# A change to a kernel

A Trainium2 kernel in raw Bass. Each change is traced through the code before it is run; then its result is given, and at the end why.

## The inputs

From the reference program:

~~~python
D_MODEL = 1024
BATCH = 1
SEQ = 256
DEPTH = 1
GRID_W = 64
N_META = 16
EPS = 1e-6
NA_HEADS = 8
NA_HEAD_DIM = 64
NA_WIDTH = NA_HEADS * NA_HEAD_DIM
NA_WIN_H = 8
NA_WIN_W = 16
HG_HEADS = 4
HG_DK = 128
HG_DV = 128
HG_KDIM = HG_HEADS * HG_DK
HG_VDIM = HG_HEADS * HG_DV
HG_CHUNK = 16
D_FF = 4 * D_MODEL
IN_SPLIT = (NA_WIDTH, NA_WIDTH, NA_WIDTH,
            HG_KDIM, HG_KDIM, HG_KDIM, HG_VDIM, HG_VDIM,
            D_MODEL, D_MODEL)
IN_COLS = sum(IN_SPLIT)
DEPTH_2 = 2
CHUNK = 64
POOL_WINDOWS = (2, 4, 8, 16)
POOL_GROUP = D_MODEL // 4
POOL_WIDTH = 4 * POOL_GROUP
SGU_LEN = 128
SGU_HEAD_DIM = 128
SGU_WIDTH = D_MODEL
SGU_HEADS = SGU_WIDTH // SGU_HEAD_DIM
GLA_HEADS = 4
GLA_KW = D_MODEL // 2
GLA_VW = D_MODEL
GLA_DK = GLA_KW // GLA_HEADS
GLA_DV = GLA_VW // GLA_HEADS
GLA_RANK = 16
GLA_TAU = 16.0
SB_HEAD_DIM = 128
SB_WIDTH = D_MODEL
SB_HEADS = SB_WIDTH // SB_HEAD_DIM
SB_QBLOCK = 128
EVEN_IN = sum(EVEN_SIZES)
ODD_IN = sum(ODD_SIZES)
N_ODD = DEPTH_2 // 2
def setup_inputs(seed=0):
    out = dict(first_inputs(seed))
    for name, value in second_inputs(seed + 1).items():
        if name != "x":
            out[name + "_2"] = value
    return out
def setup_inputs(seed=0):
    import zlib
    import numpy as np
    out = dict(_drawn_inputs(seed))
    spreads = {}
    factors = {'hg_norm': 3.026,
     'na_rpb': 6.484,
     'hg_lb_logits': 3.232,
     'pool_scale_2': 4.539,
     'sgu_norm_g_2': 8.0,
     'sgu_b_2': 3.517,
     'gla_gate_b_2': 7.006,
     'gla_norm_g_2': 8.0}
    for name, (base, spread) in spreads.items():
        noise = np.random.default_rng([zlib.crc32(name.encode()), seed]).standard_normal(out[name].shape)
        drawn = base * np.exp(spread * noise) if base else spread * noise
        out[name] = __import__('jax').numpy.asarray(drawn.astype(out[name].dtype))
    for name, factor in factors.items():
        out[name] = (out[name] * factor).astype(out[name].dtype)
    return out
~~~

## The kernel

This version passes the check below. Parts that the changes do not touch are left out, as marked.

~~~python
from contextlib import ExitStack
import numpy as np
import concourse.bass as bass
from concourse import mybir
F32 = mybir.dt.float32
F32R = mybir.dt.float32r
U8 = mybir.dt.uint8
ALU = mybir.AluOpType
ACT = mybir.ActivationFunctionType
AX = mybir.AxisListType
EPS = 1e-6
NRAW = 6
# ... lines 13 to 114 left out
    def up(self, name, *events):
        key = SHARE.get(name, name)
        assert self.by.setdefault(key, self.owner) == self.owner, name
        self.n[key] = self.last[name] = self.n.get(key, 0) + 1
        for ev in events:
            assert not self.known or self.value[name, ev] == self.n[key], (name, ev)
            self.value[name, ev] = self.n[key]
        return self.of(name), 1
    def at(self, name, event):
        return self.of(name), self.value[name, event] if self.known else self.value.get((name, event), 1)
# ... lines 125 to 128 left out
class Idle:
    def does(self, *a, **k):
        return self
    wait_ge = then_inc = dma_start = matmul = transpose = activation = copy = mul = preload_act_table_set = does
    copy_predicated = memset = reciprocal = scalar_tensor_tensor = tensor_copy = does
    tensor_reduce = tensor_scalar = tensor_tensor = tensor_tensor_scan = does
class Engine:
    def __init__(self, real):
        self.real, self.reached = real, {}
    def wait_ge(self, sem, value):
        if self.reached.get(sem.name, 0) < value:
            self.reached[sem.name] = value
            self.real.wait_ge(sem, value)
    def dma_start(self, *a, **k):
        return self.real.dma_start(*a, **k)
    def matmul(self, *a, **k):
        return self.real.matmul(*a, **k)
    def transpose(self, *a, **k):
        return self.real.transpose(*a, **k)
    def activation(self, *a, **k):
        return self.real.activation(*a, **k)
    def copy(self, *a, **k):
        return self.real.copy(*a, **k)
# ... lines 152 to 163 left out
    def tensor_copy(self, *a, **k):
        return self.real.tensor_copy(*a, **k)
# ... lines 166 to 169 left out
    def tensor_tensor(self, *a, **k):
        return self.real.tensor_tensor(*a, **k)
    def tensor_tensor_scan(self, *a, **k):
        return self.real.tensor_tensor_scan(*a, **k)
class Walk:
    def __init__(self, unit_of, feed, between):
        self.unit_of, self.feed, self.between = unit_of, feed, between
        self.side, self.steps, self.left = [], 1, set()
# ... lines 178 to 190 left out
    def tiles(self, label, name, c0, c1, start, unit, leave, k0=0, nk=8, width=256, t0=0):
# ... lines 192 to 204 left out
    def rows(self, label, name, c0, c1, start, unit, leave):
# ... lines 206 to 221 left out
        self.items, self.n, self.units = items, 0, 0
# ... lines 223 to 230 left out
    runs = list(runs)
# ... lines 232 to 241 left out
def build(nc, ws, par, cst, msk, xt, xk, biasd, negwd, late, bsd, wtd, crd, out):
    items = plan()
# ... lines 244 to 246 left out
    with ExitStack() as ctx:
        def sbt(stack, name, shape, dt=F32):
            return stack.enter_context(nc.sbuf_tensor(name, shape, dt))
        def sem(name):
            return ctx.enter_context(nc.semaphore(name))
        c = Counts(sem)
        up, at, now = c.up, c.at, c.now
# ... lines 254 to 260 left out
        rsB = sbt(ctx, "rsB", [128, 272])
# ... lines 262 to 272 left out
        sq2 = sbt(ctx, "sq2", [128, 272])
        sqp = sbt(ctx, "sqp", [128, 48])
        sq3 = sbt(ctx, "sq3", [128, 272])
        sq = [sq0, sq1, sq2, sq3]
        vt = [sbt(ctx, f"vt{i}", [128, 272]) for i in range(3)]
# ... lines 278 to 284 stand in the diff
        pxu.close()
        ph1 = ExitStack()
        ff = sbt(ph1, "ff", [128, 4, 256])
# ... lines 288 to 295 left out
        pna = ExitStack()
        bp = sbt(pna, "bp", [128, 32])
        bias = sbt(pna, "bias", [128, 8, 416])
        negw = sbt(pna, "negw", [128, 416])
        rsK = sbt(pna, "rsK", [128, 288])
        phk = ExitStack()
        hK = sbt(phk, "hK", [128, 8, 272])
        phk.close()
        qT = sbt(pna, "qT", [128, 4, 2, 128])
# ... lines 305 to 312 stand in the diff
        pna.close()
        phg = ExitStack()
        SF = [sbt(phg, f"SF{i}", [128, 2, 256]) for i in range(2)]
# ... lines 316 to 341 left out
        B0, B1, F0, F1 = (B0h, B0l), (B1h, B1l), (F0h, F0l), (F1h, F1l)
# ... lines 343 to 345 left out
        shc = sbt(ph2, "shc", [128, 9])
# ... lines 347 to 368 left out
        pgl = ExitStack()
        gq = sbt(pgl, "gq", [128, 4, 256])
        gk = sbt(pgl, "gk", [128, 4, 256])
        gv = sbt(pgl, "gv", [128, 2, 1024])
        KI = sbt(pgl, "KI", [128, 4, 256])
# ... lines 374 to 380 stand in the diff
        dl = sbt(pgl, "dl", [128, 4, 4])
        oG = [flat(z[:, 2 * i:2 * i + 2, :]) for z in (A2, A3) for i in range(2)]
        pgl.close()
# ... lines 384 to 395 left out
        def bk(*key):
            return banks[bank_of[key]] if c.known or key in bank_of else banks[0]
        AT_ONCE = ("even", "odd")
        ALONE = ("k", "oo2", "zf", "a", "qk", "glr")
# ... lines 400 to 419 left out
        one = {n: sem("l_" + n) for n in ("cst", "par", "crow", "bias", "negw", "h", "msk", "wT", "bS", "late", "w0", "out")}
# ... lines 421 to 450 left out
        def scores(b, hh):
# ... lines 452 to 466 left out
        def sync_program(e):
            c.start("sp")
            e.dma_start(P[:, :], par).then_inc(one["par"], 16)
            for n in range(3):
                e.dma_start(hK[:, 2 * n:2 * n + 2, :], xk[:, 2 * n:2 * n + 2, :]).then_inc(x_sem[n], 16)
                if n == 0:
                    e.dma_start(slot(0)[:, 0:512], ws[0][:, 0:512]).then_inc(one["w0"], 16)
                    e.dma_start(slot(0)[:, 512:1024], ws[0][:, 512:1024]).then_inc(raw_sem[0], 16)
            for i in range(1, len(items)):
                if i == 2:
                    e.dma_start(hK[:, 6:8, :], xk[:, 6:8, :]).then_inc(x_sem[3], 16)
                if i == 4:
                    e.dma_start(C[:, :], cst).then_inc(one["cst"], 16)
                if i == mats[even0 + AHEAD] + NRAW:
                    e.wait_ge(*at("x2_low", 7))
                    e.wait_ge(*at("x2_high", 7))
                    e.dma_start(wT[:, :, :], wtd).then_inc(one["wT"], 16)
                    e.dma_start(bS[:, :, :], bsd).then_inc(one["bS"], 16)
                if i >= NRAW:
                    if items[i - NRAW][0] == "m":
                        e.wait_ge(*low_at(mats.index(i - NRAW)))
                    else:
                        e.wait_ge(*at("ada", i - NRAW))
                        if i - NRAW == last_ada:
                            e.dma_start(crow[:, :], late).then_inc(one["late"], 16)
                e.dma_start(slot(i), ws[i]).then_inc(raw_sem[i % NRAW], 16)
            for g in range(4):
                e.wait_ge(*at("out", g))
                e.dma_start(out[:, 2 * g:2 * g + 2, :], wide(gc, g)).then_inc(one["out"], 16)
            e.wait_ge(one["out"], 64)
        def tensor_program(e):
# ... lines 498 to 503 left out
            class Banks:
                def __init__(self, base):
                    self.base, self.freed, self.i = base, [()] * 4, 0
                def take(self, *key):
                    while self.freed[self.i % 4] is None:
                        self.i += 1
                    n = self.i % 4
                    self.i += 1
                    for event in self.freed[n]:
                        e.wait_ge(*at(*event))
                    self.freed[n] = None
                    bank_of[key] = self.base + n
                    return banks[self.base + n]
                def give(self, key, *events):
                    self.freed[bank_of[key] - self.base] = events
# ... lines 519 to 537 left out
            def t_tiles(label, name, c0, c1, X, ready, freed, k0=0, nk=8, n0=0, n1=256, width=256, xk=0, t0=0,
# ... lines 539 to 545 left out
                def unit(j, q, kn, tiles):
# ... lines 547 to 550 left out
                    hi, lo = (x.rearrange("p (k n) -> p k n", n=width) for x in half(j))
# ... lines 552 to 574 left out
            def t_pairs(label, name, c0, c1, X, ready, freed, ring, k0=0, t0=0, group=None, nk=8, n0=0, xk=0):
# ... lines 576 to 581 left out
                def unit(j, q, kn, tiles):
                    e.wait_ge(*low_at(j))
                    hi, lo = (x.rearrange("p (k n) -> p k n", n=256) for x in half(j))
# ... lines 585 to 597 left out
            def t_rows(label, name, c0, c1, X, ready, freed, tokens):
# ... lines 599 to 601 left out
                def unit(j, q, kn, width, col):
                    e.wait_ge(*low_at(j))
                    hi, lo = (x.rearrange("p (k n) -> p k n", n=width) for x in half(j))
# ... lines 605 to 624 left out
            def square_sum(site, k, *freed):
# ... lines 626 to 628 left out
                e.wait_ge(one["cst"], 16)
# ... lines 630 to 650 left out
            def mean_squares():
                units.append(0)
                if len(units) == 3:
                    sums.clear()
                    e.wait_ge(*at("cleared", 3))
                    ps = side.take("sums", "mix")
                    e.wait_ge(one["cst"], 16)
# ... lines 658 to 660 left out
                    side.give(("sums", "mix"), ("rs", "mix"))
            sums.append(mean_squares)
            scaling = scaled(12)
            w.side.append(scaling)
            t_tiles("k", "w_in", 512, 1024, XU, unnormed("mix"), lambda t: [("kT", t)], n1=272)
            t_tiles("q", "w_in", 0, 512, XU, unnormed("mix"), lambda t: [("qT", t)])
# ... lines 667 to 681 stand in the diff
                        e.wait_ge(*at("prob", s - 1))
                        e.wait_ge(one["cst"], 16)
                        e.transpose(ps[:, 0:128], S[:, 0:128], cst_("ident"))
                        e.transpose(ps[0:112, 256:384], S[:, 64:176], cst_("ident"))
                        e.transpose(ps[0:112, 384:512], S[:, 208:320], cst_("ident"))
                        e.transpose(ps[:, 128:256], S[:, 288:416], cst_("ident")).then_inc(*up("turn", s - 1))
# ... lines 688 to 708 stand in the diff
            ps = side.take("rcol")
            e.wait_ge(*at("rs", "mix"))
            for b, t in enumerate((0, 144, 64)):
                m = e.matmul(ps[:, 2 * b:2 * b + 2], rsK[:, t:t + 128], cst_("ident", 2), start=True, stop=True)
            m.then_inc(*up("rcol_turn", 0))
            side.give(("rcol",), ("rcol", 0))
# ... lines 715 to 721 left out
            def recurrence():
                yield
                def levels(g):
                    for b in LEVELS:
                        yield
                        ps = side.take("level", g, b)
# ... lines 728 to 818 left out
            def pool_product(n):
                j = unit_of["pool_w", 4 * n, 0]
                e.wait_ge(*low_at(j))
                hi, lo = (x.rearrange("p (k n) -> p k n", n=256) for x in half(j))
# ... lines 823 to 836 left out
            def sgu():
                for hh in range(8):
# ... lines 839 to 845 left out
                    side.give(("sgu", hh), ("sgu_z", hh))
# ... lines 847 to 860 left out
            square_sums("odd", ("eo1", 7), ("rs", "odd"), todo=((), (7,)))
            t_tiles("eo1", "even_out", 0, 1024, (B1h, B1l), lambda k: [("yb0_high", k), ("yb0_low", k)],
                    lambda t: [("h_eo", (1, t))], k0=8)
# ... lines 864 to 878 stand in the diff
                if hh % 2 == 0:
                    side.take("gsum", hh // 2)
                e.wait_ge(*at("go_add", hh))
                e.matmul(bk("gsum", hh // 2)[:, 256 * (hh % 2):256 * (hh % 2) + 256], cst_("ones"),
                         sq_of("go", (hh, 0))[:, 0:256], start=True, stop=True).then_inc(*up("go_sum", hh))
            def gla():
                for _ in range(5):
                    yield
                for hh in range(4):
                    ps = side.take("gs", hh)
                    e.wait_ge(*at("gla_keys", hh // 2))
                    e.wait_ge(*at("gla_far", hh // 2))
                    for n in range(4):
                        po, co = 64 * (n % 2), 64 * (n // 2)
                        e.matmul(ps[po:po + 64, co:co + 64], KI[:, hh, 64 * n:64 * n + 64],
# ... lines 894 to 907 left out
                    for v in range(2):
                        vs = slice(256 * hh + 128 * v, 256 * hh + 128 * v + 128)
# ... lines 910 to 914 left out
                    side.give(("go", hh), ("go_copy", hh))
# ... lines 916 to 919 left out
                for r in range(2):
                    side.give(("gsum", r), ("go_rs", r))
# ... lines 922 to 928 left out
            def low_rank(j, q, kn, tiles):
                e.wait_ge(*at("beside", 0))
                w2 = half(j)[0].rearrange("p (k n) -> p k n", n=128)
                for k in range(8):
# ... lines 933 to 939 stand in the diff
                side.give(("glr", 0), ("glr_norm", 0))
            w.tiles("glr", "odd_in", 2048, 2176, lambda tiles: side.take("glr", 0), low_rank, low_rank_done, width=128)
            first("qk", "odd_in", F0, "odd")
# ... lines 943 to 948 left out
            def breaking(hh):
                j, p = hh % 2, hh // 2
                qq, kk, vv = kqv[p % 3]
                ps = side.take("sz", hh)
# ... lines 953 to 957 left out
                side.give(("sz", hh), ("sb_z", hh))
# ... lines 959 to 963 left out
                hi, lo = slp[hh % 2]
# ... lines 965 to 980 left out
                t_tiles(f"sq{p}", "odd_in", 2064 + 256 * p, 2320 + 256 * p, X, X_of("odd"),
                        lambda t: [("sb_q", 2 * p + t)])
                t_tiles(f"sk{p}", "odd_in", 3088 + 256 * p, 3344 + 256 * p, X, X_of("odd"),
                        lambda t: [("sb_k", 2 * p + t)])
# ... lines 985 to 996 left out
        def scalar_program(e):
# ... lines 998 to 1004 left out
            def feed_for(j):
                for i, u, it in feed.until(j + 1 + LEAD):
                    if it[0] == "m":
# ... lines 1008 to 1010 left out
                        if u == 0:
                            e.copy(half(u)[0][:, 512:1024], slot(i)[:, 512:1024]).then_inc(*up("high", u))
                        else:
                            e.copy(half(u)[0], slot(i)).then_inc(*up("high", u))
            w = Walk(unit_of, feed_for, nothing)
            class Ring:
                def __init__(self, n):
                    self.freed, self.i = [()] * n, 0
                def take(self):
                    while self.freed[self.i % len(self.freed)] is None:
                        self.i += 1
                    n = self.i % len(self.freed)
                    self.i += 1
                    for event in self.freed[n]:
                        e.wait_ge(*at(*event))
                    self.freed[n] = None
                    return n
                def give(self, n, *events):
                    self.freed[n] = events
# ... lines 1030 to 1044 left out
            def to(label, dst, name, event, scale=None, n=256):
                def leave(ts):
                    for t in ts:
                        e.wait_ge(*at("mm", (label, t)))
                        if scale is None:
                            e.copy(dst(t), tile(label, t, n)).then_inc(*up(name, event(t)))
# ... lines 1051 to 1066 left out
            def rsqrt(site, ps, N, after, rs=rsB):
                e.wait_ge(*at(*after))
                e.activation(lnb[:, 0:N], ps, ACT.Ln, bias=EPS, scale=1.0 / 1024).then_inc(*up("ln", site))
                e.wait_ge(*now("ln"))
                e.activation(rs[:, 0:N], lnb[:, 0:N], ACT.Exp, scale=-0.5).then_inc(*up("rs", site))
            def unnormed_high(site, dst, k, event, scale):
                e.wait_ge(*at(*event))
                e.activation(dst[:, k, 0:256], h[:, k, 16:272], ACT.Identity, scale=scale).then_inc(
                    *up("xu_high", (site, k)))
            def shift_high(dst, layer):
                e.copy(dst[:, :, 256:258], bc(adaT[:, layer, 0:8], [[1, 8], [0, 2]])).then_inc(
                    *up("shift_high", layer))
            def shifted_high(site, layer, k):
                e.wait_ge(*at("xn", (site, k)))
                e.wait_ge(*at("mm", xa_end[site]))
                e.activation(XAh[:, k, 16:272], va[k % 3], ACT.Identity, bias=adaT[:, layer, k:k + 1]).then_inc(
                    *up("xa_high", (site, k)))
            def shifted(label, t, dst, name):
                e.wait_ge(*at(label + "_scaled", t))
                e.activation(dst, dst, ACT.Identity, bias=shc[:, t:t + 1]).then_inc(*up(name, t))
            table(LN_SET)
            e.wait_ge(one["par"], 16)
            for k in range(8):
                e.wait_ge(x_sem[k // 2], 16)
                e.activation(XUh[:, k, 0:272], hK[:, k, :], ACT.Identity, scale=par_("norm_mix", k)).then_inc(
                    *up("xu_high", ("mix", k)))
                if k == 0:
                    e.wait_ge(one["w0"], 16)
                    e.copy(half(0)[0][:, 0:512], slot(0)[:, 0:512]).then_inc(*up("first_high", 0))
# ... lines 1096 to 1106 left out
            e.dma_start(h[:, :, :], xt).then_inc(one["h"], 16)
            e.dma_start(bias[:, :, :], biasd).then_inc(one["bias"], 16)
            e.dma_start(negw[:, :], negwd).then_inc(one["negw"], 16)
            def scaled():
                for _ in range(8):
                    yield
                for k in range(8):
                    e.wait_ge(*at("xn", ("mix", k)))
                    e.copy(XAh[:, k, 0:272], vt_of("mix", k)[:, :]).then_inc(*up("xa_high", ("mix", k)))
# ... lines 1116 to 1125 left out
            def attention():
                for s in range(10):
                    if s < 8:
                        S, nm = sP[s % 3], nmr[s % 3]
                        e.wait_ge(*at("most", s))
                        for b in range(2):
                            e.activation(S[:, 208 * b:208 * b + 208], S[:, 208 * b:208 * b + 208], ACT.Exp,
                                         bias=nm[:, b:b + 1], accum_out=nm[:, 2 + b:3 + b]).then_inc(
                                             *up("exp", (s, b)))
                        yield
                    if 1 <= s <= 8:
# ... lines 1137 to 1151 stand in the diff
                for b in range(3):
                    e.wait_ge(*at("mm", ("v", 0, b)))
                    n = 112 if b == 2 else 128
                    e.mul(vM[:, :] if b == 2 else vN[:, b, :], bk("v", 0, b)[0:n, :], rcol[0:n, 2 * b:2 * b + 1]).then_inc(
                        *up("v", (0, b)))
            def meta_rows(label, N, M):
                def leave(col):
                    for b in range(3):
                        d, n = (M[:, :], 32) if b == 0 else (N[:, b - 1, :], 128)
                        e.wait_ge(*at("mm", (label, col, b)))
                        e.copy(d, bk(label, col, b)[0:n, :]).then_inc(*up(label, (col, b)))
                return leave
            def rows(label, name, c0, c1, leave):
                w.rows(label, name, c0, c1, nothing, nothing, leave)
            w.side[:] = [in_turn(scaling, attention())]
            w.steps = 2
            e.dma_start(crow[:, :], crd).then_inc(one["crow"], 16)
            e.wait_ge(*at("rcol_turn", 0))
            e.copy(rcol[:, :], bk("rcol")[:, 0:6]).then_inc(*up("rcol", 0))
# ... lines 1171 to 1181 left out
            e.wait_ge(*at("na_low", 3))
            e.dma_start(m32, msk).then_inc(one["msk"], 16)
            e.wait_ge(one["crow"], 16)
            e.activation(flat(gna[:, 0:4, :]), crow[:, :], ACT.Tanh, scale=0.5).then_inc(*up("par", "c"))
            def recurrence():
                yield
                def levels(g):
                    e.wait_ge(*at("gates", ("zb", 2 * g + 1)))
                    e.copy(SF[g][:, :, :], wide(ff, g))
                    e.copy(EP[g][:, :, :], wide(fb, g)).then_inc(*up("factors", g))
                    F_, B_, KF, KB = (wide(z, g) for z in (ff, fb, kf, kb))
                    last = None
                    for b in LEVELS:
                        if 0 < b < 256:
# ... lines 1196 to 1204 left out
                            e.copy(yh[1], fh[1]).then_inc(*up("xy", (g, b, 0)))
                            e.copy(yh[0], bh[0]).then_inc(*up("xy", (g, b, 1)))
                            e.copy(xh[0], kfh[0]).then_inc(*up("xy", (g, b, 2)))
                            e.copy(xh[1], kbh[1]).then_inc(*up("xy", (g, b, 3)))
# ... lines 1209 to 1229 left out
                for r in range(2):
                    v = flat((SF if r == 0 else EP)[0][:, :, :])
                    e.wait_ge(*at("ro_sum", 2 * r + 1))
                    e.activation(v, bk("rsum", r)[:, :], ACT.Ln, bias=EPS, scale=1.0 / 128).then_inc(*up("ro_ln", r))
# ... lines 1234 to 1237 left out
                for hh in range(4):
                    e.wait_ge(*at("ro_gated", hh))
                    e.copy(B0h[:, 4 + hh, 0:256], oS[hh]).then_inc(*up("hg_high", hh))
# ... lines 1241 to 1257 left out
            def mixed(ts):
                for t in ts:
                    e.wait_ge(*at("mixed", t))
                    e.wait_ge(*at("mm", xa_end["x2"]))
                    e.copy(XAh[:, t, 16:272], gna[:, t, :]).then_inc(*up("x2_high", t))
# ... lines 1263 to 1271 left out
            def up_to(label, g):
                def leave(ts):
# ... lines 1274 to 1279 left out
                    for t in ts:
# ... lines 1281 to 1286 left out
                        e.copy(u_parts(g)[0][:, t, 0:256], u2[m][:, :]).then_inc(*up("u_high", (g, t)))
# ... lines 1288 to 1290 left out
            def up0_out(ts):
                up_to("up0", 0)(ts)
                if ts[0] == 4:
# ... lines 1294 to 1299 left out
                    e.wait_ge(*at("vs", "final"))
                    e.activation(nfs[:, :], nfs[:, :], ACT.Ln, bias=EPS).then_inc(*up("par", "final_ln"))
# ... lines 1302 to 1338 left out
            def pool_side():
                for g in range(4):
                    for _ in range(3 + g // 2):
                        yield
                    for n in range(2):
                        e.wait_ge(*at("pf", g))
                        e.wait_ge(*at("mm", b_end["p"]))
                        e.copy(B1h[:, 2 * g + n, 0:256], pf[g % 2][:, n, :]).then_inc(*up("p_high", 2 * g + n))
            w.side.append(pool_side())
            def straight(label, dst):
                def leave(col):
                    for b in range(2):
                        e.wait_ge(*at("mm", (label, col, b)))
                        e.copy(dst(col, b), bk(label, col, b)[:, :]).then_inc(*up(label, (col, b)))
# ... lines 1353 to 1366 left out
            def ga_out(ts):
                if ts[0] == 0:
                    e.wait_ge(*at("vn_mean", 1))
                    e.activation(ss[:, :, 4:5], ss[:, :, 4:5], ACT.Ln, bias=EPS, scale=1.0 / 1024).then_inc(
# ... lines 1371 to 1376 left out
            def pool_product(n):
                feed_for(unit_of["pool_w", 4 * n, 0])
                for t in range(4 * n, 4 * n + 4):
                    e.wait_ge(*at("ya0", t))
                    e.wait_ge(*at("mm", b_end["ya0"]))
                    e.copy(B0h[:, t, 0:256], vt_of("ya0", t)[:, 0:256]).then_inc(*up("ya0_high", t))
# ... lines 1383 to 1387 left out
            def yb0_high(t):
                e.wait_ge(*at("yb0", t))
                e.wait_ge(*at("mm", b_end["yb0"]))
                e.copy(B1h[:, t, 0:256], vt_of("yb0", t)[:, 0:256]).then_inc(*up("yb0_high", t))
# ... lines 1392 to 1415 left out
            def odd_first():
                a2 = [flat(wide(A2, g)) for g in range(2)]
                for step in range(1, 12):
                    if step == 2:
# ... lines 1420 to 1426 stand in the diff
                    if step in LEFT["odd"]:
                        for t in (2 * LEFT["odd"][step], 2 * LEFT["odd"][step] + 1):
                            shifted("qk", t, gq[:, t, :] if t < 4 else gk[:, t - 4, :], "gqk")
                    for g in range(2):
                        if step == 7 + g:
                            e.wait_ge(*at("lr", g))
                            for j in range(2):
                                hh = 2 * g + j
                                x = e.activation(A2[:, hh, :], bk("lr", g)[:, 256 * j:256 * j + 256], ACT.Abs,
                                                 bias=par_("gate_b", hh))
                            x.then_inc(*up("la", ("abs", g)))
                        if step == 9 + g:
# ... lines 1439 to 1441 left out
                            e.activation(a2[g], a2[g], ACT.Ln, bias=1.0).then_inc(*up("la", ("ln", g)))
                    yield
            def gla():
# ... lines 1445 to 1479 left out
                for r in range(2):
                    v = flat(wide(A1, r))
                    e.wait_ge(*at("go_sum", 2 * r + 1))
                    e.activation(v, bk("gsum", r)[:, :], ACT.Ln, bias=EPS, scale=1.0 / 256).then_inc(*up("go_ln", r))
# ... lines 1484 to 1487 left out
                for j in range(8):
# ... lines 1489 to 1492 left out
                    e.copy(B0h[:, j, 0:256], oG[j // 2][:, 256 * (j % 2):256 * (j % 2) + 256]).then_inc(
# ... lines 1494 to 1497 left out
            tiles("glr", "odd_in", 2048, 2176, nothing, width=128)
# ... lines 1499 to 1507 left out
            e.copy(neg[:, :], C[:, CCOLS["negones"][0]:CCOLS["neguc"][0] + 128]).then_inc(*up("neg", 0))
            def breaking(hh):
# ... lines 1510 to 1513 left out
                e.copy(z[:, :], bk("sz", hh)[:, 0:384]).then_inc(*up("sb_z", hh))
# ... lines 1515 to 1521 left out
                e.activation(l[:, :], l[:, :], ACT.Ln, bias=1.0).then_inc(*up("sb_s", (hh, 2)))
# ... lines 1523 to 1525 left out
                e.copy(slp[hh % 2][0][:, :], l[:, :]).then_inc(*up("sb_high", hh))
# ... lines 1527 to 1532 left out
            def late_high(hh):
                e.wait_ge(*at("yb1", hh))
                e.wait_ge(*at("mm", b_end["yb1"]))
                e.copy(B1h[:, hh, 0:256], vt_of("yb1", hh)[:, 0:256]).then_inc(*up("yb1_high", hh))
            for p in range(4):
# ... lines 1538 to 1546 left out
                def sb_rows(col):
                    for b in range(2):
                        e.wait_ge(*at("mm", (f"sv{p}", 0, b)))
                        e.copy(vv[:, b, :], bk(f"sv{p}", 0, b)[:, 0:256]).then_inc(*up("sb_v", (p, b)))
                if p == 0:
                    e.wait_ge(*at("go", 3))
                tiles(f"sq{p}", "odd_in", 2064 + 256 * p, 2320 + 256 * p, sb_to(f"sq{p}", qq, "sb_q", 128 ** -0.5))
                tiles(f"sk{p}", "odd_in", 3088 + 256 * p, 3344 + 256 * p, sb_to(f"sk{p}", kk, "sb_k", 1.0))
# ... lines 1555 to 1558 left out
            def oo_out(ts):
                for t in ts:
                    square("out", t, ("h_oo", (1, t)))
                    if t < 7:
                        e.activation(gc[:, t, :], h[:, t, 16:272], ACT.Identity, scale=par_("final_g", t)).then_inc(
# ... lines 1564 to 1568 left out
        def vector_program(e):
            c.start("dve")
            feed = Feed(items)
            def feed_for(j):
                for i, u, it in feed.until(j + 1 + AHEAD):
                    if it[0] == "m":
                        e.wait_ge(*at("high", u))
                        hi, lo = half(u)
                        c = slice(512 if u == 0 else 0, 1024)
# ... lines 1578 to 1584 stand in the diff
                    _, layer, t = it
                    e.wait_ge(*landed(i))
                    e.wait_ge(*at("vs", "c"))
                    e.scalar_tensor_tensor(slot(i), slot(i), 0.5, crow[:, :], ALU.mult, ALU.mult,
# ... lines 1589 to 1647 left out
            e.wait_ge(one["par"], 16)
            for k in range(8):
# ... lines 1650 to 1653 left out
                if k == 0:
                    e.wait_ge(*at("first_high", 0))
                    hi, lo = half(0)
                    e.tensor_tensor(lo[:, 0:512], slot(0)[:, 0:512], hi[:, 0:512].bitcast(F32), ALU.subtract).then_inc(
# ... lines 1658 to 1672 left out
            def scaled():
# ... lines 1674 to 1676 left out
                for k in range(8):
# ... lines 1678 to 1682 left out
                    e.wait_ge(one["h"], 16)
# ... lines 1684 to 1697 left out
            def rows(label, name, c0, c1):
# ... lines 1699 to 1708 left out
            def k_out(ts):
                for t in ts:
                    e.wait_ge(*at("mm", ("k", t)))
                    e.wait_ge(*at("rs", "mix"))
                    e.tensor_tensor(kT[:, t, 0:272], bk("k", t)[:, 0:272], rsK[:, 0:272], ALU.mult).then_inc(*up("kT", t))
            def q_out(ts):
                for t in ts:
                    e.wait_ge(*at("mm", ("q", t)))
                    e.scalar_tensor_tensor(qT[:, t, :, :], in_halves(tile("q", t)), 0.125, both_halves(rsK), ALU.mult,
                                           ALU.mult).then_inc(*up("qT", t))
# ... lines 1719 to 1722 left out
            e.tensor_scalar(hp[:, 0:4], pars("hg_norm"), 0.5, None, ALU.mult).then_inc(*up("vs", "hp0"))
            e.tensor_scalar(hp[:, 4:12], pars("pool_scale"), 0.5, None, ALU.mult).then_inc(*up("vs", "hp1"))
            e.tensor_scalar(hp[:, 12:20], pars("gla_g"), 0.5, None, ALU.mult).then_inc(*up("vs", "hp"))
# ... lines 1726 to 1744 left out
            def attention():
                def mask(hh):
                    e.wait_ge(one["bias"], 16)
                    e.wait_ge(one["negw"], 16)
                    e.tensor_tensor(bias[:, hh, :], bias[:, hh, :], negw[:, :], ALU.add).then_inc(*up("bias", hh))
# ... lines 1750 to 1754 left out
                for s in range(10):
                    if s < 7:
                        mask(s + 1)
                    if s < 8:
                        S, nm, ps = sP[s % 3], nmr[s % 3], bk("scores", s)
                        e.wait_ge(*at("scores", s))
                        e.wait_ge(*at("bias", s))
# ... lines 1762 to 1765 left out
                        e.tensor_tensor(S[:, :], ps[:, 0:416], bias[:, s, :], ALU.add).then_inc(*up("score", s))
                        e.wait_ge(*now("score"))
# ... lines 1768 to 1779 left out
                            e.tensor_tensor(by_eights(B0l[:, p, :]), eights(bk("pv", p)[:, 0:256]),
                                            by_eights(B0h[:, p, :].bitcast(F32)), ALU.subtract).then_inc(
                                                *up("na_low", p))
# ... lines 1783 to 1909 left out
            def up_low(g):
                def leave(ts):
                    for t in ts:
                        hi, lo = u_parts(g)
# ... lines 1914 to 1931 left out
            e.tensor_tensor(nfs[:, :], pars("norm_final"), pars("norm_final"), ALU.mult).then_inc(*up("vs", "final"))
# ... lines 1933 to 1976 left out
            e.wait_ge(one["wT"], 16)
# ... lines 1978 to 1982 left out
            def late(name, j, n):
                hi, lo = (B0, B1)[n]
                low((hi[:, j, 0:256], lo[:, j, 0:256]), vt_of(name, j)[:, 0:256], (name + "_high", j),
                    name + "_low", j)
            def sgu():
                for hh in range(8):
                    e.wait_ge(*at("sgu", hh))
                    e.wait_ge(one["bS"], 16)
# ... lines 1991 to 2041 left out
            def eo0_out(ts):
# ... lines 2043 to 2046 left out
                for t in ts:
# ... lines 2048 to 2050 left out
                    e.scalar_tensor_tensor(h[:, t, 16:272], h[:, t, 16:272], par_("norm_final", t), rsB[:, 0:256],
# ... lines 2052 to 2058 left out
            def eo_out(ts):
                add_to_h("eo1", "h_eo", lambda t: (1, t), gate0)(ts)
                if ts[0] == 0:
                    shift_low(F0, 1)
                for t in ts:
                    unnormed_low("odd", F0, t, G1[:, 1, t:t + 1])
            tiles("eo1", "even_out", 0, 1024, eo_out, k0=8)
            def odd_first():
                for step in range(1, 12):
# ... lines 2068 to 2075 stand in the diff
                        for t in (2 * LEFT["odd"][step], 2 * LEFT["odd"][step] + 1):
                            times_norm("qk", t, gq[:, t, :] if t < 4 else gk[:, t - 4, :], rsB[:, 0:256])
                    if step in (8, 9):
                        g = step - 8
                        e.wait_ge(*at("lr", g))
                        e.wait_ge(*at("la", ("abs", g)))
                        for j in range(2):
                            hh = 2 * g + j
                            x = e.tensor_scalar(A1[:, hh, :], bk("lr", g)[:, 256 * j:256 * j + 256],
# ... lines 2085 to 2089 left out
            def log_decay(g):
# ... lines 2091 to 2095 left out
                e.wait_ge(one["late"], 16)
                e.tensor_tensor_scan(y, anew, x, 0.0, ALU.mult, ALU.add).then_inc(
# ... lines 2098 to 2163 left out
            tiles("glr", "odd_in", 2048, 2176, nothing, width=128)
# ... lines 2165 to 2173 left out
            def breaking(hh):
# ... lines 2175 to 2180 left out
                hi, lo = slp[hh % 2]
                e.wait_ge(*at("sb_high", hh))
                e.tensor_tensor(lo[:, :], l[:, :], hi[:, :].bitcast(F32), ALU.subtract).then_inc(*up("sb_low", hh))
                yield
                e.wait_ge(*at("after", hh))
                e.tensor_tensor(z[:, :], bk("after", hh)[:, 0:384], z[:, :], ALU.add).then_inc(*up("sb_sum", hh))
# ... lines 2187 to 2201 left out
                tiles(f"sq{p}", "odd_in", 2064 + 256 * p, 2320 + 256 * p, nothing)
                tiles(f"sk{p}", "odd_in", 3088 + 256 * p, 3344 + 256 * p, nothing)
# ... lines 2204 to 2217 left out
            for g in range(4):
# ... lines 2219 to 2221 left out
                e.tensor_tensor(wide(gc, g), wide(gc, g), bc(rsB[:, 0:256], [[0, 2], [1, 256]]), ALU.mult).then_inc(
                    *up("out", g))
        def gpsimd_program(e):
# ... lines 2225 to 2228 left out
            def rows(label, name, c0, c1):
# ... lines 2230 to 2416 left out
            tiles("glr", "odd_in", 2048, 2176, width=128)
# ... lines 2418 to 2424 left out
                tiles(f"sq{p}", "odd_in", 2064 + 256 * p, 2320 + 256 * p)
                tiles(f"sk{p}", "odd_in", 3088 + 256 * p, 3344 + 256 * p)
# ... lines 2427 to 2458 left out
def constants():
# ... lines 2460 to 2476 left out
    return cst, msk.reshape(128, 896).astype(np.float32)
def kernel(**inputs):
    import concourse.bacc as bacc
    from concourse.bass_utils import run_bass_kernel_spmd as run
    x = {k: np.asarray(v) for k, v in inputs.items()}
    mats = {"w_in": x["w_in"][0], "w_na_out": x["w_na_out"][0], "w_hg_out": x["w_hg_out"][0], "w_o": x["w_o"][0],
            "w_up": x["w_up"][0], "w_down": x["w_down"][0], "even_in": x["even_in_w_2"][0],
            "pool_w": x["pool_w_2"][0].reshape(1024, 256), "even_out": x["even_out_w_2"][0],
            "odd_in": x["odd_in_w_2"][0], "odd_out": x["odd_out_w_2"][0]}
    items = plan()
    ws = np.empty((len(items), 128, 1024), np.float32)
    for n, it in enumerate(items):
        if it[0] == "m":
            _, name, k, nk, c, w = it
            ws[n] = mats[name][128 * k:128 * (k + nk), c:c + w].reshape(nk, 128, w).transpose(1, 0, 2).reshape(128, -1)
# ... lines 2492 to 2499 stand in the diff
         "hg_norm": x["hg_norm"], "lb": x["hg_lb_logits"], "ada_b": x["ada_b_2"],
         "norm_g": x["norm_g_2"], "pool_scale": x["pool_scale_2"], "sgu_g": x["sgu_norm_g_2"],
         "gate_b": x["gla_gate_b_2"], "gla_g": x["gla_norm_g_2"], "final_g": x["final_g_2"]}
# ... lines 2503 to 2505 left out
    xt = tok.T.reshape(8, 128, 272).transpose(1, 0, 2)
    n = np.arange(256)
    row, col = n % 32 // 8, n // 32 * 8 + n % 8
# ... lines 2509 to 2511 left out
    bias, negw = np.zeros((128, 8, 416), np.float32), np.zeros((128, 416), np.float32)
    for b in range(2):
        for j, key in enumerate(keys[b]):
            if key >= 0:
                q = slice(128 * b, 128 * b + 128)
                dc = np.clip(col[key] - col[q], -15, 15) + 15
                bias[:, :, 208 * b + j] = x["na_rpb"][0][:, row[key] - row[q] + 7, dc].T
                first = np.clip(col[q] - 8, 0, 48)
                negw[:, 208 * b + j] = np.where((col[key] >= first) & (col[key] < first + 16), 0.0, -1e30)
    bs = np.broadcast_to(x["sgu_b_2"][0][None], (128, 8, 128))
# ... lines 2522 to 2528 stand in the diff
    nc = bacc.Bacc("TRN2", target_bir_lowering=False, num_devices=1)
    args = [nc.dram_tensor(k, v.shape, mybir.dt.from_np(v.dtype), kind="ExternalInput").ap()
            for k, v in arrays.items()]
# ... lines 2532 to 2535 left out
    return np.ascontiguousarray(y.transpose(1, 0, 2).reshape(1024, 256).T).reshape(1, 256, 1024)
~~~

## The check

Each version is built for the chip and then run in the instruction-level simulator with its race detector on. The run must end, and the outputs must be finite and agree with the reference within bounds. A version can fail by a data race, a semaphore race, a deadlock, NaN or inf, wrong values, a read of memory that it has not written, or a refusal by the build. The simulator fills memory that was never written with NaN and refuses most reads of bytes that still belong to an earlier tile.

## Change 1, to the kernel above

~~~diff
--- before.py
+++ after.py
@@ -278,7 +278,7 @@
         th = [sbt(ctx, f"th{i}", [128, 272]) for i in range(2)]
         va = [x[:, 0:256] for x in vt]
         crow = sbt(ctx, "crow", [128, 1024])
-        anew, gw = crow[:, 0:512], crow[0:32, 512:1024]
+        anew, gw = crow[:, 0:512], crow[:, 512:640]
         pxu = ExitStack()
         XU = [sbt(pxu, f"XU{n}", [128, 8, 320], F32R) for n in "hl"]
         XUh, XUl = XU
@@ -305,8 +305,8 @@
         kT = sbt(pna, "kT", [128, 4, 320])
         vN = sbt(pna, "vN", [128, 2, 512])
         vM = sbt(pna, "vM", [112, 512])
-        PT = [sbt(pna, f"PT{i}", [128, 256]) for i in range(2)]
-        PTm = [sbt(pna, f"PTm{i}", [112, 256]) for i in range(2)]
+        PT = [sbt(pna, f"PT{i}", [128, 256]) for i in range(2)] + [sq2[:, 0:256]]
+        PTm = [sbt(pna, f"PTm{i}", [112, 256]) for i in range(2)] + [sq3[0:112, 0:256]]
         rcol = sbt(pna, "rcol", [128, 6])
         nmr = [sbt(pna, f"nm{i}", [128, 6]) for i in range(3)]
         sP = [sbt(pna, f"sP{i}", [128, 448])[:, 0:416] for i in range(3)]
@@ -374,7 +374,7 @@
         K2 = sbt(pgl, "K2", [128, 4, 128])
         K3 = sbt(pgl, "K3", [128, 4, 128])
         At = [sbt(pgl, f"At{i}", [128, 384]) for i in range(2)]
-        glr = sbt(pgl, "glr", [32, 256])
+        glr = sbt(pgl, "glr", [128, 256])
         A1 = sbt(pgl, "A1", [128, 4, 256])
         A2 = sbt(pgl, "A2", [128, 4, 256])
         A3 = sbt(pgl, "A3", [128, 4, 256])
@@ -667,15 +667,18 @@
             def attention():
                 for s in range(10):
                     if s < 8:
-                        po = 64 * (s % 2)
-                        ps = side.take("scores", s)
-                        e.wait_ge(*at("qT", s // 2))
-                        e.wait_ge(*at("kT", s // 2))
-                        for b in range(2):
-                            m = e.matmul(ps[:, 208 * b:208 * b + 208], qT[po:po + 64, s // 2, b, :],
-                                         kT[po:po + 64, s // 2, 64 * b:64 * b + 208], start=True, stop=True)
-                        m.then_inc(*up("scores", s))
-                        side.give(("scores", s), ("score", s))
+                        if s % 2 == 0:
+                            pair = [side.take("scores", s + i) for i in range(2)]
+                            e.wait_ge(*at("qT", s // 2))
+                            e.wait_ge(*at("kT", s // 2))
+                            for b in range(2):
+                                for i, po in enumerate((0, 64)):
+                                    m = e.matmul(pair[i][:, 208 * b:208 * b + 208], qT[po:po + 64, s // 2, b, :],
+                                                 kT[po:po + 64, s // 2, 64 * b:64 * b + 208], start=True, stop=True)
+                                    if b:
+                                        m.then_inc(*up("scores", s + i))
+                            for i in range(2):
+                                side.give(("scores", s + i), ("score", s + i))
                         yield
                     if 1 <= s <= 8:
                         S, ps = sP[(s - 1) % 3], side.take("turn", s - 1)
@@ -688,21 +691,24 @@
                         side.give(("turn", s - 1), ("turned", s - 1))
                         yield
                     if 2 <= s <= 9:
-                        hh = s - 2
-                        if hh % 2 == 0:
-                            side.take("pv", hh // 2)
-                        vs = slice(64 * hh, 64 * hh + 64)
-                        e.wait_ge(*at("turned", hh))
-                        e.wait_ge(*at("v", (0, 2)))
-                        po = 64 * (hh % 2)
-                        for b in range(2):
-                            o = bk("pv", hh // 2)[po:po + 64, 128 * b:128 * b + 128]
-                            z, n = slice(0, 80) if b else slice(64, 112), slice(128 * b, 128 * b + 128)
-                            e.matmul(o, vN[:, b, vs], PT[hh % 2][:, n], start=True, stop=False)
-                            m = e.matmul(o, vM[z, vs], PTm[hh % 2][z, n], start=False, stop=True)
-                        m.then_inc(*up("pv", hh))
-                        if hh % 2:
-                            side.give(("pv", hh // 2), ("na_high", hh // 2), ("na_low", hh // 2))
+                        if s % 2:
+                            p = s // 2 - 1
+                            ps = side.take("pv", p)
+                            e.wait_ge(*at("turned", 2 * p))
+                            e.wait_ge(*at("turned", 2 * p + 1))
+                            e.wait_ge(*at("v", (0, 2)))
+                            for b in range(2):
+                                z, n = slice(0, 80) if b else slice(64, 112), slice(128 * b, 128 * b + 128)
+                                for hh in (2 * p, 2 * p + 1):
+                                    po = 64 * (hh % 2)
+                                    e.matmul(ps[po:po + 64, n], vN[:, b, 64 * hh:64 * hh + 64], PT[hh % 3][:, n],
+                                             start=True, stop=False)
+                                for hh in (2 * p, 2 * p + 1):
+                                    po = 64 * (hh % 2)
+                                    m = e.matmul(ps[po:po + 64, n], vM[z, 64 * hh:64 * hh + 64], PTm[hh % 3][z, n],
+                                                 start=False, stop=True)
+                            m.then_inc(*up("pv", p))
+                            side.give(("pv", p), ("na_high", p), ("na_low", p))
                         yield
             w.side[:] = [in_turn(scaling, attention())]
             w.steps = 2
@@ -864,15 +870,17 @@
             def odd_first():
                 for step in range(1, 12):
                     if step == 6:
+                        ps = [side.take("lr", g) for g in range(2)]
+                        e.wait_ge(*at("glr", 0))
+                        e.wait_ge(one["late"], 16)
+                        for j in range(2):
+                            for g in range(2):
+                                rows = slice(64 * j + 32 * g, 64 * j + 32 * g + 32)
+                                m = e.matmul(ps[g][:, 256 * j:256 * j + 256], gw[rows, :], glr[rows, :], start=True,
+                                             stop=True)
+                                if j:
+                                    m.then_inc(*up("lr", g))
                         for g in range(2):
-                            ps = side.take("lr", g)
-                            e.wait_ge(*at("glr", 0))
-                            e.wait_ge(one["late"], 16)
-                            for j in range(2):
-                                hh = 2 * g + j
-                                m = e.matmul(ps[:, 256 * j:256 * j + 256], gw[:, 128 * hh:128 * hh + 128], glr[:, :],
-                                             start=True, stop=True)
-                            m.then_inc(*up("lr", g))
                             side.give(("lr", g), ("la", ("abs", g)), ("lr_neg", g))
                     yield
             def go_sum(hh):
@@ -933,7 +941,7 @@
                     for event in unnormed("odd")(k):
                         e.wait_ge(*at(*event))
                     for n in range(2):
-                        m = e.matmul(bk("glr", 0)[0:32, 0:258], w2[:, k, 0:32], F0[1 - n][:, k, 0:258],
+                        m = e.matmul(bk("glr", 0)[:, 0:258], w2[:, k, :], F0[1 - n][:, k, 0:258],
                                      start=k == 0 and n == 0, stop=k == 7 and n == 1)
                 m.then_inc(*up("mm", ("glr", 0), ("unit", j)))
             def low_rank_done(tiles):
@@ -1137,15 +1145,15 @@
                         hh = s - 1
                         ps = bk("turn", hh)
                         e.wait_ge(*at("turn", hh))
-                        if hh >= 2:
-                            e.wait_ge(*at("pv", hh - 2))
-                        e.copy(PT[hh % 2][:, :], ps[:, 0:256])
-                        e.copy(PTm[hh % 2][:, :], ps[0:112, 256:512]).then_inc(*up("turned", hh))
+                        if hh >= 3:
+                            e.wait_ge(*at("pv", (hh - 3) // 2))
+                        e.copy(PT[hh % 3][:, :], ps[:, 0:256])
+                        e.copy(PTm[hh % 3][:, :], ps[0:112, 256:512]).then_inc(*up("turned", hh))
                         yield
                     if s >= 2:
                         if s % 2:
                             p = s // 2 - 1
-                            e.wait_ge(*at("pv", s - 2))
+                            e.wait_ge(*at("pv", p))
                             e.copy(by_eights(B0h[:, p, :]), eights(bk("pv", p)[:, 0:256])).then_inc(*up("na_high", p))
                         yield
             def v_out(col):
@@ -1420,7 +1428,7 @@
                         rsqrt("odd", bk("sums", "odd")[:, 0:256], 256, ("sums", ("odd", 7)))
                     if step == 5:
                         e.wait_ge(*at("glr_norm", 0))
-                        e.activation(glr[:, :], glr[:, :], ACT.Identity, bias=shc[0:32, 8:9]).then_inc(
+                        e.activation(glr[:, :], glr[:, :], ACT.Identity, bias=shc[:, 8:9]).then_inc(
                             *up("glr", 0))
                     for k in MADE["odd"].get(step, ()):
                         shifted_high("odd", 1, k)
@@ -1578,7 +1586,7 @@
                         e.tensor_tensor(lo[:, c], slot(i)[:, c], hi[:, c].bitcast(F32), ALU.subtract).then_inc(
                             *up("low", u))
                         if it[5] == 128:
-                            hi, lo = (z.rearrange("p (k n) -> p k n", n=128)[:, :, 16:32] for z in (hi, lo))
+                            hi, lo = (z.rearrange("p (k n) -> p k n", n=16)[:, 1::2, :] for z in (hi, lo))
                             e.wait_ge(*now("low"))
                             e.tensor_copy(hi, lo).then_inc(*up("beside", 0))
                         continue
@@ -2068,8 +2076,8 @@
                     if step == 4:
                         e.wait_ge(*at("mm", ("glr", 0)))
                         e.wait_ge(*at("rs", "odd"))
-                        e.tensor_copy(shc[0:32, 8:9], bk("glr", 0)[0:32, 256:257])
-                        e.tensor_tensor(glr[:, :], bk("glr", 0)[0:32, 0:256], rsB[0:32, 0:256], ALU.mult).then_inc(
+                        e.tensor_copy(shc[:, 8:9], bk("glr", 0)[:, 256:257])
+                        e.tensor_tensor(glr[:, :], bk("glr", 0)[:, 0:256], rsB[:, 0:256], ALU.mult).then_inc(
                             *up("glr_norm", 0))
                     shifted_tokens("odd", 1, G1[:, 1, :], rsB[:, 0:256], step)
                     if step in LEFT["odd"]:
@@ -2492,8 +2500,8 @@
         else:
             _, layer, t = it
             ws[n] = x["ada_w_2"][layer, :, 128 * t:128 * t + 128].T
-    low_rank = ws[items.index(("m", "odd_in", 0, 8, 2048, 128))].reshape(128, 8, 128)
-    low_rank[:, :, 16:32] = low_rank[:, :, 0:16]
+    low_rank = ws[items.index(("m", "odd_in", 0, 8, 2048, 128))].reshape(128, 8, 8, 16)
+    low_rank[:, :, 1:, :] = low_rank[:, :, 0:1, :]
     def cols(a):
         return a.reshape(-1, 128).T
     p = {"norm_mix": x["norm_mix"], "norm_mlp": x["norm_mlp"], "norm_final": x["norm_final"],
@@ -2522,7 +2530,11 @@
     wt = x["sgu_w_2"][0].transpose(2, 0, 1)
     late = np.zeros((128, 1024), np.float32)
     late[:, 0:512] = np.arange(512) % 64 > 0
-    late[0:16, 512:1024] = late[16:32, 512:1024] = x["gla_gate_w_2"][0]
+    for g in range(2):
+        for j in range(2):
+            for n in range(2):
+                late[64 * j + 32 * g + 16 * n:64 * j + 32 * g + 16 * n + 16, 512:640] = x["gla_gate_w_2"][0][
+                    :, 256 * g + 128 * j:256 * g + 128 * j + 128]
     arrays = {"ws": ws, "par": par, "cst": cst, "msk": msk, "xt": xt, "xk": xt[:, :, own], "bias": bias, "negw": negw, "late": late,
               "bs": bs, "wt": wt, "crow": np.broadcast_to(x["c_2"].reshape(1, 1024), (128, 1024))}
     arrays = {"in_" + k: np.ascontiguousarray(v) for k, v in arrays.items()}
~~~

### Trace

1. Hunks in order.
- `gw` becomes `crow[:, 512:640]`.
- `PT` and `PTm` gain third entries aliasing `sq2[:, 0:256]` and `sq3[0:112, 0:256]`.
- `glr` becomes [128, 256].
- Tensor `scores`: two heads per even `s`, two banks taken together.
- Tensor `pv`: one product per pair at odd `s`, event now `p`, buffers indexed `hh % 3`.
- Tensor `lr`: both banks taken first, four K=32 products on rows 0, 32, 64 and 96.
- `low_rank`: 128 output rows.
- Scalar: `turned` waits and `PT` indices, the `pv` wait, and the `glr` bias.
- Vector: the low-part copy takes odd 16-column groups; `shc` and `glr` use all partitions.
- Host: `low_rank` replicated eight times, `late` gate weights relaid.

2. Do the score increments keep their numbers? At s=0, b=1 the increments are `up("scores", 0)` then `up("scores", 1)`, values 1 and 2; at s=6 they are 7 and 8. Matmuls complete in program order, so each value covers its own head. Head s uses rows 0:64 and bank `pair[0]`; head s+1 uses rows 64:128 and bank `pair[1]`. Concurrent row tiles write different banks, as the Trainium skill's PSUM page demands.

3. Can taking two banks stall the four-bank ring? Naming the first bank b0, and leaving other side users aside: sc0 b0, sc1 b1, turn0 b2, sc2 b3, sc3 b0 (waits `score` 0), turn1 b1 (`score` 1), turn2 b2 (`turned` 0), pv0 b3 (`score` 2), sc4 b0 (`score` 3), sc5 b1 (`turned` 1), turn3 b2 (`turned` 2), turn4 b3 (`na_high` 0, `na_low` 0), pv1 b0 (`score` 4). `score` 3 comes from Vector's trip s=3, fed by sc3 issued at tensor s=2. `turned` 2 is at scalar s=3, before that trip's `pv` wait. `na_low` 0 follows pv0, issued at tensor s=3. sc6 needs `score` 5, and sc5 was issued at s=4. No printed wait points forward. Every bank is given back before the next take, so the search for a non-None slot ends.

4. Reuse of the three transposed-probability slots. Scalar waits `at("pv", (hh - 3) // 2)`. hh=3 reuses slot 0 from head 0 and waits pair 0; hh=4 reuses head 1, pair 0; hh=5 reuses head 2, pair 1; hh=6 reuses head 3, pair 1; hh=7 reuses head 4, pair 2. Each is the right pair. Pair 1 is issued at tensor s=5 after `turned` 2 and 3, while scalar reaches hh=5 at s=6. Pair 3 at s=9 needs `turned` 7, made at scalar s=8. No cycle appears. `turned` is carried by the second copy; ScalarE is FIFO, and this pair of copies keeps its form.

5. Are the `pv` event names consistent? Events are now 0 to 3. The printed scalar copy waits `at("pv", p)`. Vector's waits before `na_low` stand in lines left out; its read of `bk("pv", p)` also reads `B0h`, written by `na_high` p, which waits `pv` p. Other uses of the old names cannot be checked.

6. Accumulation in `pv`. For b=0, `start=True` for the even head clears bits in quadrants 0 and 1, and for the odd head in quadrants 2 and 3. Both `start=False` products follow and add to their own columns. b=1 starts after both b=0 groups have ended; it clears bits, not data. The `vN` product of the odd head spans rows 0:128 and outputs partitions 64:128; the next `vM` product of the even head outputs 0:64, so the quadrants differ. One increment on the last matmul covers all eight.

7. Who else holds `sq2` and `sq3` while heads 2 and 5 use them? The first alias write waits `turn` 2, hence `prob` 2, scores and `kT`. `k_out` waits `rs` of "mix", and `rsqrt` follows the "mix" sums that read the squares. Earlier readers are therefore done. A later square writer must follow pair 2, the last slot-2 reader (head 5). The printed scalar recurrence path has `e.wait_ge(*at("na_low", 3))` ahead of it, but the square writers themselves are largely left out. `sqp` is a separate tensor. Shapes agree: 256 columns, and 112 partitions for the remainder.

8. The replicated low-rank weights. `reshape(128, 8, 8, 16)` makes copies 0 to 7 per k. Vector views the half as 64 groups of 16, and `1::2` picks groups 1, 3, 5, ...; each k has eight groups, so parity stays aligned. Odd copies in `hi` receive the low part. `low_rank` waits `beside`, then uses `w2[:, k, :]`. Output rows 32m+0:16 hold the high product and 32m+16:32 the low one; `F0[1 - n]` adds both activation parts. [128, 258] fp32 fits one bank.

9. Gate layout. Host rows 64j+32g+16n hold columns 256g+128j onward, which is head 2g+j. The tensor slices rows 64j+32g for both operands and writes bank g, columns 256j. Both n copies carry the same gate weight, so high and low sum correctly. `late` lands all of `crow`, guarded by `one["late"]`. `shc[:, 8:9]` and `glr` are written on 128 partitions by Vector before `glr_norm`, then read by Scalar. `glr` costs the same bytes per partition as before. Start partition 96 is a legal row tile per the Trainium skill's tensor engine page.

10. Do the `lr` products collide among themselves? The sequence is rows 0 to bank 0, rows 32 to bank 1, rows 64 to bank 0, rows 96 to bank 1. Each writes 128 partitions. The first and third are different row tiles writing all quadrants of one bank, with only a product of another row group between. The Trainium skill's PSUM page says hardware may overlap these and raise a collision. No wait separates them; the columns 0:256 and 256:512 do not help on silicon. Byte ranges are disjoint, so no value is overwritten in program order, but whether the race detector applies the row-tile rule inside one queue is not shown.

11. Bits for `lr`: j=0 starts and stops, then j=1 clears bits of the same bank only. j=0's data stays. Increments `lr` 0 then `lr` 1 come on the j=1 products, after the j=0 ones. Two takes held at once need two free banks of four; `glr` was given back, and no printed holder exhausts the ring.

12. Weighing. Attention indices, waits, aliases and gate numbers close. Riskiest is step 10: a possible B if the detector treats one-queue row tiles as concurrent. The riskiest alias, `sq2`, closes against earlier readers by `e.wait_ge(*at("rs", "mix"))`. With disjoint bytes and in-order matmul completion, the forecast leans to a pass, with the bank conflict as the main rival.

Verdict before the run: it passes the check (chance of passing: 62 in 100).

### Result

The version failed with a data race.

~~~text
PsumBankConflict: PSUM bank conflict (core 0): PE WRITE(bank6) and the earlier PE WRITE(bank6) both use PSUM bank 6, partitions 0-31, and nothing orders them: the earlier instruction is PE instruction #4945 and engine PE is only synchronized with PE instructions through #4896. PSUM collision: two Tensor Engine matmuls from different row tiles (stationary operands at SBUF partitions 0 and 64, tiling mode 32x128) write the same PSUM bank quadrant (partitions 0-127 and 0-127) without ordering. The PE array runs different row tiles of one tiling mode concurrently; on trn2 this is NRT error 1004 (PSUM_COLLISION) at 4 or more fp32 columns per matmul and silently wrong sums at 1-2 columns.
Prior Instruction I-6323 :  PE Matmult wait:S[l_late]>=16 out=[dt.float32@bank6_set:[[512, 128], [1, 256]]] in=[dt.float32@glr_set:[[256, 32], [1, 256]], dt.float32@crow_set+512:[[1024, 32], [1, 128]]] start_tensor_calc=True stop_tensor_calc=True tile_size=(32, 128) tile_position=(0, 0) 
Current Instruction I-6325 :  PE Matmult out=[dt.float32@bank6_set+256:[[512, 128], [1, 256]]] in=[dt.float32@glr_set+16384:[[256, 32], [1, 256]], dt.float32@crow_set+66048:[[1024, 32], [1, 128]]] start_tensor_calc=True stop_tensor_calc=True tile_size=(32, 128) tile_position=(64, 0)  update:S[s_lr]++1
~~~

## Trying a fix

Step 10 found it: I-6323 (rows 0) and I-6325 (rows 64) write bank 6, all 128 partitions, unordered. The second bank has the same slip with rows 32 and 96. A repair needs a completion wait per bank, which keeps the four row tiles and takes no extra bank.

~~~diff
--- before.py
+++ after.py
@@ -877,8 +877,9 @@
                             for g in range(2):
                                 rows = slice(64 * j + 32 * g, 64 * j + 32 * g + 32)
+                                if j:
+                                    e.wait_ge(*at("lr", ("first", g)))
                                 m = e.matmul(ps[g][:, 256 * j:256 * j + 256], gw[rows, :], glr[rows, :], start=True,
                                              stop=True)
-                                if j:
-                                    m.then_inc(*up("lr", g))
+                                m.then_inc(*up("lr", g if j else ("first", g)))
                         for g in range(2):
                             side.give(("lr", g), ("la", ("abs", g)), ("lr_neg", g))
~~~

The first products raise `lr` to 1 and 2, and each second product waits for its bank's first one, so both same-bank pairs are ordered. Readers still name `at("lr", g)`, now 3 and 4, after both halves. All increments come from the tensor engine in order, and no semaphore is added. The remaining risk is a later fault in the widened low-rank path or in left-out users of these counts; it looks small. Chance of passing: 88 in 100.

The patched version passed the check.

The passing run agrees that ordering each bank's two products closes the conflict; the patched version was not run on a chip. The patch cures the fault; products of the two banks may still overlap, but no longer all four row tiles at once. "A repair needs a completion wait per bank" is too strong: choosing the row tile from `g` alone, with the gate columns relaid, would also divide the tiles by bank.

## Why change 1 failed

The deciding rule is on the Trainium skill's PSUM page: two TensorE writes from different row tiles of one tiling mode may not meet unordered in one bank and quadrant. Before the change `glr` had 32 partitions, so all four gate products used the row tile at partition 0, where queue order is enough. The fault is real on a chip: the page measures an error at four or more fp32 columns, and these products write 256.

The trace in hindsight. Step 10 reached the exact pair and then weakened it with "whether the race detector applies the row-tile rule inside one queue is not shown". A hazard measured on silicon is not waived for one queue, and `slice(64 * j + 32 * g, 64 * j + 32 * g + 32)` beside `ps[g]` shows it without a run.

Step 12 is false where it leans on "disjoint bytes and in-order matmul completion". The rule goes by bank and quadrant, and completion in order does not stop two row tiles running at once. The conflict should have decided the forecast, since no wait divides the products.

Step 3 is false in "Every bank is given back before the next take": `pair = [side.take("scores", s + i) for i in range(2)]` takes its second bank while the first is still held. Its search still ends, because the printed attention takes hold at most two of the four banks at once, and this caused no fault.

Step 6 checked quadrants and accumulation bits but never the row tiles of the `vM` products. Its lines stand in the patched version, which passed, so no fault shows there.

To carry over. When matmuls with a small contraction are spread over row tiles, list row tile and bank for each product. Two different row tiles of one tiling mode writing one bank and quadrant with no wait or explicit drain to order them are a collision on trn2, even on one queue and in disjoint columns.
